# A change to a kernel

A Trainium2 kernel in raw Bass. Each change is traced through the code before it is run; then its result is given, and at the end why.

## The inputs

From the reference program:

~~~python
D_MODEL = 1024
BATCH = 1
SEQ = 256
DEPTH = 2
N_A_LAYERS = DEPTH // 2
N_B_LAYERS = DEPTH - N_A_LAYERS
CONV_WIDTH = 3
SB_HEADS = 16
SB_HEAD_DIM = D_MODEL // SB_HEADS
Q_BLOCK = 128
PEER_HEADS = 8
PEER_N_KEYS = 128
PEER_N_EXPERTS = PEER_N_KEYS * PEER_N_KEYS
PEER_KEY_DIM = 128
PEER_QUERY_DIM = 2 * PEER_KEY_DIM
PEER_TOPK = 16
TOKEN_CHUNK = 128
RMS_EPS = 1e-6
kernel_name = "yoco_shortconv_stickbreaking_peer"
_drawn_inputs = setup_inputs
def setup_inputs(seed: int = 0) -> dict:
    key = jax.random.key(seed)
    ks = jax.random.split(key, 16)
    D = D_MODEL
    f32 = jnp.float32
    nrm = lambda k, shape, s: jax.random.normal(k, shape, f32) * s
    return {
        "x": nrm(ks[0], (BATCH, SEQ, D), 1.0),
        "norm_mix": 1.0 + nrm(ks[1], (DEPTH, D), 0.02),
        "norm_ffn": 1.0 + nrm(ks[2], (DEPTH, D), 0.02),
        "conv_w_in": nrm(ks[3], (N_A_LAYERS, D, 3 * D), D ** -0.5),
        "conv_kernel": nrm(ks[4], (N_A_LAYERS, CONV_WIDTH, D), CONV_WIDTH ** -0.5),
        "conv_w_out": nrm(ks[5], (N_A_LAYERS, D, D), D ** -0.5),
        "norm_kv": 1.0 + nrm(ks[6], (D,), 0.02),
        "w_kv": nrm(ks[7], (D, 2 * SB_HEADS * SB_HEAD_DIM), D ** -0.5),
        "attn_w_q": nrm(ks[8], (N_B_LAYERS, D, SB_HEADS * SB_HEAD_DIM), D ** -0.5),
        "attn_w_o": nrm(ks[9], (N_B_LAYERS, SB_HEADS * SB_HEAD_DIM, D), D ** -0.5),
        "peer_w_query": nrm(ks[10], (DEPTH, D, PEER_HEADS * PEER_QUERY_DIM), D ** -0.5),
        "peer_subkeys": nrm(ks[11], (DEPTH, PEER_HEADS, 2, PEER_N_KEYS, PEER_KEY_DIM), PEER_KEY_DIM ** -0.5),
        "peer_u": nrm(ks[12], (DEPTH, PEER_N_EXPERTS, D), D ** -0.5),
        "peer_v": nrm(ks[13], (DEPTH, PEER_N_EXPERTS, D), PEER_HEADS ** -0.5),
        "norm_final": 1.0 + nrm(ks[14], (D,), 0.02),
    }
def setup_inputs(seed=0):
    import zlib
    import numpy as np
    out = dict(_drawn_inputs(seed))
    spreads = {}
    factors = {'norm_kv': 3.89, 'norm_final': 2.877}
    for name, (base, spread) in spreads.items():
        noise = np.random.default_rng([zlib.crc32(name.encode()), seed]).standard_normal(out[name].shape)
        drawn = base * np.exp(spread * noise) if base else spread * noise
        out[name] = __import__('jax').numpy.asarray(drawn.astype(out[name].dtype))
    for name, factor in factors.items():
        out[name] = (out[name] * factor).astype(out[name].dtype)
    return out
~~~

## The kernel

This version passes the check below. Parts that the changes do not touch are left out, as marked.

~~~python
from contextlib import ExitStack
import concourse.bass as bass
from concourse import mybir
F32 = mybir.dt.float32
U32 = mybir.dt.uint32
ALU = mybir.AluOpType
ACT = mybir.ActivationFunctionType
AX_X = mybir.AxisListType.X
P = 128
EPS = 1e-6
FOUND = -3.0e38
MASKED = -1.0e4
# ... lines 13 to 17 left out
GROUP = 8
def trunk(nc, x, norm_mix, norm_ffn, conv_w_in, conv_kernel, conv_w_out, norm_kv, w_kv,
          attn_w_q, attn_w_o, peer_w_query, peer_subkeys, peer_u, peer_v, norm_final, out):
    _, T, D = x.shape
    LAYERS, HEADS, _, KEYS, KD = peer_subkeys.shape
    EXPERTS = peer_u.shape[1]
    TAPS = conv_kernel.shape[1]
    CH = T // P
    KT = D // P
    TOPK = 16
    DH = 64
    PAIRS = D // (2 * DH)
    NH = CH * HEADS
    STEPS = LAYERS * NH
    GROUPS = TOPK // GROUP
    assert (CH, KEYS, KD, COLS) == (2, P, P, 2 * P) and GROUPS == 2 and D == PAIRS * P and KT == PAIRS
    W_EARLY = (U_SLOTS + V_SLOTS) // 2
    assert U_SLOTS == GROUP and V_SLOTS == GROUP and TAPS == 3 and LAYERS == 2
    NB = D // COLS
    TAIL_PE = (8, 9, 10, 12)
    TAIL_DVE = (11, 13, 14)
    BY_PE = GROUP - 1
    PE_ROWS = GROUPS * BY_PE
    SLOTS = HEADS * GROUPS
    fills, FILL = [], {}
    turn = {"block": [0, 1], "side": [2, 3]}
    def fill(by, bank, *name):
        if bank in turn:
            turn[bank].reverse()
            bank = turn[bank][1]
        FILL[name] = len(fills)
        fills.append((by, bank))
    PARTS = ((2, "act"), (1, "dve"), (0, "dve"))
    LATER = [1, 2, 3, 0]
    def fills_of_conv(c, j, parts=PARTS):
        for part, by in parts:
            fill(by, "block", "conv", c, j, part)
    def fills_of_query(layer, c, hd):
        fill("act", "block", "query", layer, c, hd)
        fill("act", "side", "score", layer, c, hd)
    RAW_PARTS = tuple((part, "dve") for part, _ in PARTS)
    TURNED_AT = {0: 0, 2: 1}
    fill("act", 0, "vectors")
    for j in range(NB):
        if j in TURNED_AT:
            for half in range(2):
                fill("dve", "side", "turn", "mix0", TURNED_AT[j], half)
        fills_of_conv(0, j, RAW_PARTS[:1])
        if j == 0:
            fill("act", "side", "factor")
        fills_of_conv(0, j, RAW_PARTS[1:])
    fill("act", 2, "turn", "ffn0", 0, 0)
    fill("act", 3, "subkeys", 0, 0)
    fill("act", 1, "subkeys", 0, 1)
    fill("act", 0, "turn", "ffn0", 0, 1)
    fill("act", 2, "query", 0, 0, 0)
    fill("act", 3, "subkeys", 0, 2)
    fill("act", 1, "score", 0, 0, 0)
    fill("act", 0, "subkeys", 0, 3)
    for j, at in ((LATER[0], (0, 1, 0)), (LATER[1], (2, 3, 2)), (LATER[2], (1, 0, 1))):
        for (part, by), bank in zip(PARTS, at):
            fill(by, bank, "conv", 1, j, part)
# ... lines 80 to 86 stand in the diff
    for t in range(SLOTS):
        if t - 1 in ASKED:
            fill("act", "side", "score", 0, *ASKED[t - 1])
        if t in ASKED:
            fill("act", "block", "query", 0, *ASKED[t])
        if t == 0:
# ... lines 93 to 106 stand in the diff
    for asked in LAST_ASKED:
        fill("act", "block", "query", 0, *asked)
    halves, HALF = [], {}
    def half_block(*name):
        HALF[name] = len(halves)
        halves.append(name)
    def fills_of_pair(c, m, bank):
        half_block("queries", c, m)
        fill("act", bank, "queries", c, m)
    def fills_of_scoring(c, m, bank):
        fill("act", bank, "scoring", c, m)
    def fills_of_logits(c, j):
        for e in range(2):
            fill("dve", 2 + e, "z", c, j, e)
    PAIRS_OF_HEADS = HEADS // 2
    PAIR_ORDER = ((0, 1, 2, 3), (2, 3, 0, 1))
    assert NB == 4 and SLOTS == 16 and PAIRS_OF_HEADS == 4
    for c in range(CH):
        for half in range(2):
            fill("dve", 2 + half, "turn", "kv", c, half)
        if c == 0:
            for i, asked in enumerate(LAST_ASKED):
                fill("act", 2 + i, "score", 0, *asked)
        fill("act", 0, "key", c, 0)
        fill("act", 1, "qry", c, 0)
        fills_of_logits(c, 0)
        half_block("values", c, c)
        fill("act", 0, "values", c, c)
        fill("act", 1, "key", c, 1)
        if c == 0:
            fill("act", 0, "qry", c, 1)
            half_block("keys", c)
            fill("act", 1, "keys", c)
            fill("act", 0, "heads", c, 0)
            fills_of_logits(c, 1)
            half_block("qrys", c)
            fill("act", 0, "qrys", c)
            half_block("values", c, 1)
            fill("act", 0, "heads", c, 1)
            fills_of_logits(c, 2)
            fill("act", 1, "values", c, 1)
        else:
            half_block("values", c, 0)
            fill("act", 0, "values", c, 0)
            fill("act", 1, "qry", c, 1)
            fill("act", 0, "heads", c, 0)
            fills_of_logits(c, 1)
            half_block("keys", c)
            fill("act", 1, "keys", c)
            half_block("qrys", c)
            fills_of_pair(0, 2, 1)
            fills_of_scoring(0, 2, 1)
            fill("act", 0, "qrys", c)
            fill("act", 1, "heads", c, 1)
            fills_of_logits(c, 2)
        if c == 0:
            fill("act", 1, "subkeys", 1, 0)
        else:
            fills_of_pair(0, 3, 1)
        fill("act", 0, "heads", c, 2)
        fills_of_logits(c, 3)
        if c == 0:
# ... lines 169 to 177 left out
        for half in range(2):
# ... lines 179 to 182 left out
        for half in range(2):
# ... lines 184 to 211 left out
    for q in range(NB):
        stream_whole(conv_w_out[0], q * COLS, ("out0", q // 2), "out0", q)
# ... lines 214 to 290 left out
    NORM_ORDER = [("mix0", 0), ("mix0", 1), ("ffn0", 0), ("ffn0", 1), ("kv", 0), ("ffn1", 0), ("kv", 1), ("ffn1", 1),
                  ("final", 0), ("final", 1)]
    with ExitStack() as ctx:
# ... lines 294 to 359 left out
        for half in (scores[:, HEADS:, :], scores[:, :HEADS, :]):
# ... lines 361 to 430 left out
        def wait_input(eng, norm, c):
            if norm == "mix0":
                eng.wait_ge(x_loaded[c], 16)
            elif norm == "ffn0":
                wait_read(eng, "out0", 1)
# ... lines 436 to 540 left out
        def _(pe):
# ... lines 542 to 619 left out
            def out_half(c, half):
                bank = take("out0", half) if c else sums[:, half, :]
                for q in range(2):
                    last = to_tokens(bank[:, q * COLS:(q + 1) * COLS], weights_of("out0", 2 * half + q),
                                     gatedT[:, :, c * P:(c + 1) * P], last_group=(c == 0 and half + q == 0))
                last.then_inc(bank_done if c else out_done, 1)
# ... lines 626 to 635 left out
            def first_query():
                bank, w = take("query", 0, 0, 0), weights_of("query", 0, 0)
                for kh in range(2):
                    wait_read(pe, "turn", "ffn0", 0, kh)
# ... lines 640 to 742 left out
            def mixer_slot(c, t):
                if t == 0:
                    if c == 0:
                        score(0, *ASKED[SLOTS - 1])
# ... lines 747 to 821 left out
                    out_block(c, 0)
                    out_block(c, 1)
                if t == 11:
                    wait_read(pe, "heads", c, 3)
                    out_block(c, 2)
                    out_block(c, 3)
                    if c == 0:
                        spread_gain(c)
                if t == 12:
                    transpose_norm("ffn1", c)
                    wait_read(pe, "turn", "ffn1", c, 1)
                    query_pair(c, 0)
                if t == 13:
                    score_pair(c, 0)
                    if c == 1:
                        spread_gain(c)
                if t == 14:
                    query_pair(c, 1)
                if t == 15:
                    score_pair(c, 1)
            pe.wait_ge(consts, 5)
            for n in (4, 4):
                nc.tensor.matmul(sums[:, 0, 0:n * P], minus1[:], minus1[:].unsqueeze(1).to_broadcast([P, n, P]), start=True, stop=True)
            pe.wait_ge(consts, 10)
            pe.wait_ge(vec_loaded, 16 * 3)
            bank = take("vectors")
            nc.tensor.transpose(bank[:, 0:48], vec_rows[0:48, :], ident[0:48, 0:48]).then_inc(bank_done, 1)
            def conv_group(c, j, parts=PARTS, second_half_of=None):
                for part, _ in parts:
                    to_features(take("conv", c, j, part), weights_of("conv", j, part), xT[:, :, c * P:(c + 1) * P], P, second_half_of)
            pe.wait_ge(x_loaded[0], 16)
            for half in range(2):
                transpose_half("mix0", 0, half, h[:, 0, :])
            wait_read(pe, "turn", "mix0", 0, 0)
            conv_group(0, 0, RAW_PARTS[:1], ("turn", "mix0", 0, 1))
            pe.wait_ge(normed, normed_count("mix0", 0))
            nc.tensor.matmul(take("factor")[:, 0:P], minus1[:], factor_diag, start=True, stop=True).then_inc(bank_done, 1)
            conv_group(0, 0, RAW_PARTS[1:])
            pe.wait_ge(gains_loaded, 16 * 3)
            for half in range(2):
                spread_half(xn_near[:, half, :], 8, half).then_inc(gain_spread, 1)
            for j in range(1, NB):
                if j in TURNED_AT:
                    transpose_norm("mix0", TURNED_AT[j])
                conv_group(0, j)
            for half in range(2):
                out_half(0, half)
            pe.wait_ge(scaled, 1)
            transpose_half("ffn0", 0, 0, xn)
            transpose_subkeys(0, [0, 1])
            pe.wait_ge(scaled, 2)
            transpose_half("ffn0", 0, 1, xn)
            first_query()
            transpose_subkeys(0, [2])
            score(0, 0, 0)
            transpose_subkeys(0, [3])
            wait_read(pe, "turn", "mix0", 1, 1)
            for j in LATER[:3]:
                conv_group(1, j)
            query(0, 0, 1)
            score(0, 0, 1)
            for t in range(SLOTS):
# ... lines 884 to 890 stand in the diff
                if t == 0:
# ... lines 892 to 906 stand in the diff
                    n = HEADS * (1 + c) + t // GROUPS
                    if c == 1 and t == 6:
                        score_pair(0, 2)
                    combine(n, n % 2, t % GROUPS)
                    mixer_slot(c, t)
            first = (STEPS - HEADS) // 2
            combine(2 * first, 0, 0)
            query_pair(1, 2)
            combine(2 * first, 0, 1)
            score_pair(1, 2)
            query_pair(1, 3)
            combine(2 * first + 1, 1, 0)
            score_pair(1, 3)
            combine(2 * first + 1, 1, 1)
            with pe.Fori(first + 1, STEPS // 2 - 1) as i:
                combine_pair(i)
            for g in range(GROUPS):
                combine(STEPS - 2, 0, g)
            combine(STEPS - 1, 1, 0)
            combine_tail(STEPS - 1)
            assert taken[0] == len(fills) and halved[0] == len(halves)
        @block.scalar
        def _(act):
            steps = [0]
            def own(ins):
                ins.then_inc(act_step, 1)
                steps[0] += 1
                act.wait_ge(act_step, steps[0])
            read_last = [-1]
            def read(name, dst, view=lambda bank: bank, scale=1.0):
                n = FILL[name]
                assert fills[n][0] == "act" and n > read_last[0], name
                read_last[0] = n
                act.wait_ge(bank_done, n + 1)
                nc.scalar.activation(dst, view(banks[:, fills[n][1], :]), ACT.Copy, scale=scale).then_inc(bank_read["act"], 1)
            def by_tokens(bank):
                return bank.rearrange("p (k t) -> p k t", t=P)
            def norm_sums(norm, c):
                wait_input(act, norm, c)
                nc.scalar.activation(normed_at(norm, c), h[:, c, :], ACT.Square, accum_out=stat[:, 0, c:c + 1]).then_inc(squares, 1)
                estimate(norm, c)
            def turned_subkeys(layer, quarters=range(2 * HEADS // 4)):
                for j in quarters:
                    read(("subkeys", layer, j), subT[:, 4 * j:4 * j + 4, :], by_tokens)
            def turned_half(norm, c, half, dst):
                read(("turn", norm, c, half), dst[:, 4 * half:4 * half + 4, :], by_tokens)
            def turned_norm(norm, c, dst):
                for half in range(2):
                    turned_half(norm, c, half, dst)
            def estimate(norm, c):
                act.wait_ge(means, normed_count(norm, c))
                own(nc.scalar.activation(stat[:, 2, c:c + 1], stat[:, 1, c:c + 1], ACT.Ln))
                nc.scalar.activation(stat[:, 3, c:c + 1], stat[:, 2, c:c + 1], ACT.Exp, scale=-0.5).then_inc(estimates, 1)
            last_in_slot = [None, None]
            def queries(layer, c, hd):
                if (c, hd) in QUERY_SLOT:
                    slot = QUERY_SLOT[c, hd]
                    if last_in_slot[slot]:
                        wait_filled(act, *last_in_slot[slot])
                    last_in_slot[slot] = ("score", layer, c, hd)
                read(("query", layer, c, hd), query_at(layer, c, hd),
                     lambda bank: bank[:, 0:2 * P].rearrange("p (s t) -> p s t", s=2))
            def scored(layer, c, hd):
                if c == 0:
                    act.wait_ge(normed, normed_count("ffn0", 0))
# ... lines 972 to 1028 left out
            def gain_made(c):
                act.wait_ge(normed, normed_count(*(("ffn0", 1), ("ffn1", 1))[c]))
# ... lines 1031 to 1049 left out
            def mixer_slot(c, t):
                if t == 0:
                    nc.scalar.preload_act_table_set("natural_log_exp_and_others")
                    norm_sums("kv", c)
                    if c == 0:
                        queries(0, *ASKED[SLOTS - 1])
                if t == 1 and c == 0:
                    scored(0, *ASKED[SLOTS - 1])
# ... lines 1058 to 1107 left out
                        gain_made(c)
                    nc.scalar.preload_act_table_set("natural_log_exp_and_others")
                    norm_sums("ffn1", c)
                    turned_norm("ffn1", c, ffnT)
                if t == 13:
                    pair_queried(c, 0)
                if t == 14 and c == 1:
                    gain_made(c)
                if t == 15:
                    pair_queried(c, 1)
            act.dma_start(vec_rows[6 * KT:7 * KT, :], norm_ffn[1].rearrange("(k p) -> k p", p=P)).then_inc(gains_loaded, 16)
            act.dma_start(vec_rows[7 * KT:8 * KT, :], norm_final.rearrange("(k p) -> k p", p=P)).then_inc(gains_loaded, 16)
            act.dma_start(vec_rows[8 * KT:9 * KT, :], norm_ffn[0].rearrange("(k p) -> k p", p=P)).then_inc(gains_loaded, 16)
            nc.scalar.preload_act_table_set("natural_log_exp_and_others")
            wait_input(act, "mix0", 0)
            nc.scalar.activation(value[:, 0, :], h[:, 0, :], ACT.Square, accum_out=stat[:, 0, 0:1]).then_inc(squares, 1)
            act.wait_ge(consts, 10)
            read(("vectors",), vecs[:, :], lambda bank: bank[:, 0:48])
            estimate("mix0", 0)
            wait_filled(act, "factor")
            nc.scalar.activation(factor_sq, bank_of("factor")[:, 0:P], ACT.Square)
            read(("factor",), factor, lambda bank: bank[:, 0:P], scale=-1.0)
            norm_sums("mix0", 1)
            def conv_group(c, j):
                read(("conv", c, j, 2), conv_h[:, j % 2, :, c * P:(c + 1) * P],
                     lambda bank: bank[:, 0:2 * P].rearrange("p (s t) -> p s t", s=2))
            def half_squares(half):
                act.wait_ge(out_added, half + 1)
                if half:
                    act.wait_ge(half_squared, 1)
                nc.scalar.activation(find[:, :], h[:, 0, half * 512:(half + 1) * 512], ACT.Square,
                                     accum_out=stat[:, 5 * half, 0:1]).then_inc(squares if half else half_squared, 1)
            half_squares(0)
            turned_half("ffn0", 0, 0, xT[:, :, 0:P])
            turned_subkeys(0, [0, 1])
            half_squares(1)
            turned_half("ffn0", 0, 1, xT[:, :, 0:P])
            estimate("ffn0", 0)
            queries(0, 0, 0)
            turned_subkeys(0, [2])
            scored(0, 0, 0)
            turned_subkeys(0, [3])
            for j in LATER[:2]:
                conv_group(1, j)
            gates(0, 0)
            wait_read(act, "conv", 1, LATER[0], 1)
            conv_group(1, LATER[2])
            wait_filled(act, "conv", 1, LATER[2], 1)
            weigh(0, 0, 0)
            queries(0, 0, 1)
            scored(0, 0, 1)
            move_query()
            wait_read(act, "conv", 1, LATER[1], 1)
            conv_group(1, LATER[3])
            for t in range(SLOTS):
                n, g = t // GROUPS, t % GROUPS
                if t == 2:
                    queries(0, *AT_ONCE)
                    scored(0, *AT_ONCE)
                if t - 2 in ASKED:
                    scored(0, *ASKED[t - 2])
                if t > 0:
# ... lines 1170 to 1180 stand in the diff
                    norm_sums("ffn0", 1)
            for c in range(CH):
                for t in range(SLOTS):
                    n = HEADS * (1 + c) + t // GROUPS
                    if c == 1 and t == 0:
                        pair_scored(0, 1)
                    fetch_first(c, t)
                    weigh(n, n % 2, t % GROUPS)
                    if t % GROUPS == 0:
                        gates(n + 1, 1 - n % 2)
                    mixer_slot(c, t)
            first = (STEPS - HEADS) // 2
            pair_scored(1, 1)
            weigh(2 * first, 0, 0)
            gates(2 * first + 1, 1)
            nc.scalar.preload_act_table_set("natural_log_exp_and_others")
            norm_sums("final", 0)
            weigh(2 * first, 0, 1)
            pair_queried(1, 2)
            pair_scored(1, 2)
            weigh(2 * first + 1, 1, 0)
            gates(2 * first + 2, 0)
            pair_queried(1, 3)
            weigh(2 * first + 1, 1, 1)
            pair_scored(1, 3)
            with act.Fori(first + 1, STEPS // 2 - 1) as i:
                weigh_pair(i)
            weigh_pair(STEPS // 2 - 1, last=True)
            nc.scalar.preload_act_table_set("natural_log_exp_and_others")
            for half in range(2):
                cols = slice(half * D // 2, (half + 1) * D // 2)
                act.wait_ge(stream_ready, half + 1)
                nc.scalar.activation(u_row[0][:, cols], h[:, 1, cols], ACT.Square, accum_out=stat[:, 0, half:half + 1]).then_inc(squares, 1)
            act.wait_ge(means, normed_count("final", 1))
            own(nc.scalar.activation(stat[:, 2, 1:2], stat[:, 1, 1:2], ACT.Ln))
            nc.scalar.activation(stat[:, 3, 1:2], stat[:, 2, 1:2], ACT.Exp, scale=-0.5).then_inc(estimates, 1)
        @block.vector
        def _(dve):
            done = [0]
            NEAR = [("ffn0", 0), ("ffn0", 1), ("ffn1", 0), ("ffn1", 1)]
            done_near = [0]
            def mark(ins):
                ins.then_inc(dve_step, 1)
                done[0] = done[0] + 1
                return done[0]
            def need(value):
                dve.wait_ge(dve_step, value)
            def need_apart(value):
                need(value)
                if not isinstance(value, int):
                    dve.sem_inc(search_clear, 1)
            def mean_square(norm, c):
                dve.wait_ge(squares, normed_count(norm, c))
                nc.vector.tensor_scalar(stat[:, 1, c:c + 1], stat[:, 0, c:c + 1], 1.0 / D, EPS, ALU.mult, ALU.add).then_inc(means, 1)
            def refined(norm, c):
                mean, y, r, t = (stat[:, q, c:c + 1] for q in (1, 3, 4, 5))
                dve.wait_ge(estimates, normed_count(norm, c))
                need(mark(nc.vector.tensor_tensor(t, y, y, ALU.mult)))
                need(mark(nc.vector.tensor_tensor(t, t, mean, ALU.mult)))
                need(mark(nc.vector.tensor_scalar(t, t, -0.5, 1.5, ALU.mult, ALU.add)))
                return nc.vector.tensor_tensor(r, y, t, ALU.mult)
            def norm_stream(norm, c):
                mean_square(norm, c)
                need(mark(refined(norm, c)))
                r = stat[:, 4, c:c + 1]
                if norm in ("mix0", "kv"):
                    nc.vector.tensor_scalar(normed_at(norm, c), h[:, c, :], r, None, ALU.mult).then_inc(normed, 1)
                else:
                    by = gain
                    if norm == "ffn0":
                        wait_read(dve, "gain0", 1)
                    else:
                        wait_read(dve, "gain", norm == "final", 1)
                    nc.vector.scalar_tensor_tensor(out=xn[:, :], in0=h[:, c, :], scalar=r, in1=by,
                                                   op0=ALU.mult, op1=ALU.mult).then_inc(normed, 1)
            def turned_norm(norm, c, outs):
                for half in range(2):
                    wait_filled(dve, "turn", norm, c, half)
                    for t, (dst, col) in enumerate(outs):
                        g = vecs[:, col + 4 * half:col + 4 * half + 4].unsqueeze(2).to_broadcast([P, 4, P])
# ... lines 1261 to 1268 stand in the diff
                        nc.vector.tensor_tensor(at, sums[:, half, :], at, ALU.add).then_inc(out_added, 1)
                        dve.wait_ge(gain_spread, 2)
                        dve.wait_ge(out_added, half + 1)
                        nc.vector.tensor_tensor(xn[:, half * 512:(half + 1) * 512], at, xn_near[:, half, :], ALU.mult).then_inc(scaled, 1)
                    else:
                        wait_filled(dve, "out0", half)
                        nc.vector.tensor_tensor(at, bank_of("out0", half), at, ALU.add).then_inc(bank_read["dve"], 1)
            def top16(values, indices, src, scratch, start):
                need_apart(start)
                a = mark(nc.vector.max(values[:, 0:8], src))
                need_apart(a)
                r = mark(nc.vector.match_replace(scratch, values[:, 0:8], src, FOUND))
                mark(nc.vector.max_index(indices[:, 0:8], values[:, 0:8], src))
                need_apart(r)
                b = mark(nc.vector.max(values[:, 8:16], scratch))
                need_apart(b)
                return mark(nc.vector.max_index(indices[:, 8:16], values[:, 8:16], scratch))
            def first_experts():
                s = mark(nc.vector.tensor_copy(srch, score_at(0, 0)))
                for p in range(2):
                    e = top16(side_v[:, p, :], side_i[:, p, :], srch[:, p * KEYS:(p + 1) * KEYS],
                              srch2[:, p * KEYS:(p + 1) * KEYS], s)
                need(e)
                need(mark(nc.vector.tensor_tensor(cand.rearrange("p (a b) -> p a b", b=TOPK),
                                                  side_v[:, 0, :].unsqueeze(2).to_broadcast([P, TOPK, TOPK]),
                                                  side_v[:, 1, :].unsqueeze(1).to_broadcast([P, TOPK, TOPK]), ALU.add)))
                few = cand.rearrange("p (a k j) -> p a k j", a=2, j=TOPK)
                for part in range(2):
                    ks = slice(part * GROUP, (part + 1) * GROUP)
                    src = cand2 if part else cand
                    if part:
                        nc.vector.max(top[0][:, ks], src).then_inc(top_ready, 1)
                        dve.wait_ge(top_ready, 1)
                    else:
                        need(mark(nc.vector.max(top[0][:, ks], src)))
                        r = mark(nc.vector.match_replace(cand2, top[0][:, ks], cand, FOUND))
                    need(mark(nc.vector.max_index(cand_i[:, ks], top[0][:, ks], src)))
                    if part == 0:
                        need(r)
                        mark(nc.vector.tensor_scalar(negmax[:, 0:1], top[0][:, 0:1], -1.0, None, ALU.mult))
                    mark(nc.vector.tensor_scalar(digit[:, 0, ks], cand_i[:, ks], 4, None, ALU.logical_shift_right))
                    need(mark(nc.vector.tensor_scalar(digit[:, 1, ks], cand_i[:, ks], TOPK - 1, None, ALU.bitwise_and)))
                    need(mark(nc.vector.tensor_tensor(few, digit[:, :, ks].unsqueeze(3).to_broadcast([P, 2, GROUP, TOPK]),
                                                      iota[:].unsqueeze(1).unsqueeze(1).to_broadcast([P, 2, GROUP, TOPK]), ALU.is_equal)))
                    need(mark(nc.vector.tensor_tensor(few, few, side_i[:].unsqueeze(2).to_broadcast([P, 2, GROUP, TOPK]), ALU.mult)))
                    need(mark(nc.vector.tensor_reduce(picked[:, :, ks], few, AX_X, ALU.add)))
                    need(mark(nc.vector.scalar_tensor_tensor(out=expert_f[:, ks], in0=picked[:, 0, ks], scalar=float(KEYS),
                                                             in1=picked[:, 1, ks], op0=ALU.mult, op1=ALU.add)))
                    nc.vector.tensor_scalar(expert[0][:, ks], expert_f[:, ks], 0.0, None, ALU.add).then_inc(expert_ready, 1)
            def find_experts(n, at, b, layer):
                src = score_at(0, 1) if isinstance(n, int) and n == 1 else scores[:, bass.ds(at, 1), :].rearrange("p a k -> p (a k)")
                s = mark(nc.vector.tensor_copy(srch, src))
                for p in range(2):
                    e = top16(side_v[:, p, :], side_i[:, p, :], srch[:, p * KEYS:(p + 1) * KEYS],
                              srch2[:, p * KEYS:(p + 1) * KEYS], s)
                need(e)
                c = mark(nc.vector.tensor_tensor(cand.rearrange("p (a b) -> p a b", b=TOPK),
                                                 side_v[:, 0, :].unsqueeze(2).to_broadcast([P, TOPK, TOPK]),
                                                 side_v[:, 1, :].unsqueeze(1).to_broadcast([P, TOPK, TOPK]), ALU.add))
                e = top16(top[b][:], cand_i[:], cand, cand2, c)
                need(e)
                nc.vector.tensor_scalar(negmax[:, b:b + 1], top[b][:, 0:1], -1.0, None, ALU.mult).then_inc(top_ready, 1)
# ... lines 1331 to 1347 left out
            def near(c):
# ... lines 1349 to 1353 left out
                if norm == ("ffn0", 0):
# ... lines 1355 to 1440 left out
            def mixer_slot(c, t):
                if t == 0:
                    norm_stream("kv", c)
# ... lines 1444 to 1451 left out
                if t == 12:
# ... lines 1453 to 1456 left out
                    norm_stream("ffn1", c)
# ... lines 1458 to 1463 left out
            nc.vector.tensor_scalar(factor_diag, ident[:], stat[:, 4, 0:1], None, ALU.mult).then_inc(normed, 1)
            def conv_group(c, j):
                at, n = slice(c * P, (c + 1) * P), P
                u, y = conv_u[:, j % 2], conv_y[:, j % 2, :, at]
                c_bank, b_bank = (bank_of("conv", c, j, part)[:, 0:2 * n].rearrange("p (s t) -> p s t", s=2) for part in (1, 0))
                if c == 0:
                    wait_read(dve, "factor")
                    wait_filled(dve, "conv", c, j, 2)
                    nc.vector.tensor_tensor(conv_h[:, j % 2, :, at], bank_of("conv", c, j, 2)[:, 0:2 * n].rearrange("p (s t) -> p s t", s=2),
                                            factor_sq.unsqueeze(1).to_broadcast([P, 2, P]), ALU.mult).then_inc(bank_read["dve"], 1)
                wait_read(dve, "conv", c, j, 2)
                wait_filled(dve, "conv", c, j, 1)
                nc.vector.tensor_tensor(u[:, :, TAPS - 1 + at.start:TAPS - 1 + at.stop], c_bank, conv_h[:, j % 2, :, at],
                                        ALU.mult).then_inc(bank_read["dve"], 1)
                wait_read(dve, "conv", c, j, 1)
                if c == 0:
                    mark(nc.vector.tensor_copy(conv_halo[:, j], u[:, :, P:P + TAPS - 1]))
                elif c == 1:
                    need(mark(nc.vector.tensor_copy(u[:, :, P:P + TAPS - 1], conv_halo[:, j])))
                written = [0, 0]
                for i in range(TAPS):
                    for s in range(2):
                        src = u[:, s, at.start + i:at.stop + i]
                        tap = vecs[:, (3 + i) * KT + 2 * j + s:(3 + i) * KT + 2 * j + s + 1]
                        if i == 0:
                            written[s] = mark(nc.vector.tensor_scalar(y[:, s, :], src, tap, None, ALU.mult))
                        else:
                            need(written[s])
                            written[s] = mark(nc.vector.scalar_tensor_tensor(out=y[:, s, :], in0=src, scalar=tap, in1=y[:, s, :],
                                                                             op0=ALU.mult, op1=ALU.add))
                need(written[1])
                if c == 0:
                    need(mark(nc.vector.tensor_tensor(y, y, factor.unsqueeze(1).to_broadcast([P, 2, P]), ALU.mult)))
                wait_filled(dve, "conv", c, j, 0)
                nc.vector.tensor_tensor(gatedT[:, 2 * j:2 * j + 2, at], b_bank, y, ALU.mult).then_inc(bank_read["dve"], 1)
            for j in range(NB):
                if j + 1 in TURNED_AT:
                    norm_stream("mix0", TURNED_AT[j + 1])
                conv_group(0, j)
                if j + 1 in TURNED_AT:
                    turned_norm("mix0", TURNED_AT[j + 1], [(xT[:, :, P:T], 0)])
            add_mixer(0)
            dve.wait_ge(half_squared, 1)
            need(mark(nc.vector.tensor_scalar(stat[:, 1, 0:1], stat[:, 0, 0:1], 1.0 / D, EPS, ALU.mult, ALU.add)))
            dve.wait_ge(squares, normed_count("ffn0", 0))
            nc.vector.scalar_tensor_tensor(out=stat[:, 1, 0:1], in0=stat[:, 5, 0:1], scalar=1.0 / D, in1=stat[:, 1, 0:1],
                                           op0=ALU.mult, op1=ALU.add).then_inc(means, 1)
            refined("ffn0", 0).then_inc(normed, 1)
            wait_read(dve, "score", 0, 0, 0)
            first_experts()
            near(0)
            dot_group(0, 0, 0, range(4))
            conv_group(1, LATER[0])
            dot_group(0, 0, 0, range(4, GROUP))
            coefficients(0, 0, 0)
            conv_group(1, LATER[1])
            conv_group(1, LATER[2])
            wait_read(dve, "score", 0, 0, 1)
            find_experts(1, 1, 1, 0)
            second_group(0, 0, 0)
            conv_group(1, LATER[3])
            for n in range(1, HEADS):
# ... lines 1526 to 1535 stand in the diff
                for t in range(SLOTS):
                    hd = t // GROUPS
                    n = HEADS * (1 + c) + hd
                    b = n % 2
                    if t % GROUPS == 0:
                        if hd + 1 < HEADS:
                            step(n, b, chunk, n + 1 - NH * c, c,
                                 scored=("scoring", 0, (hd + 1) // 2) if c else ("score", 0, 1, hd + 1))
                        else:
                            step(n, b, chunk, n + 1 - NH, 1, scored=("scoring", c, 0))
                    else:
                        second_group(n, b, chunk)
                    mixer_slot(c, t)
            first = (STEPS - HEADS) // 2
            step(2 * first, 0, 1, HEADS + 1, 1, scored=("scoring", 1, 0))
            norm_stream("final", 0)
            second_group(2 * first, 0, 1)
            step(2 * first + 1, 1, 1, HEADS + 2, 1, scored=("scoring", 1, 1))
            second_group(2 * first + 1, 1, 1)
            looped_pairs(first + 1, STEPS // 2 - 1, per, 1, 1)
            expert_pair(STEPS // 2 - 1, 1, 1, last=True)
            last = STEPS - 1
            dve.wait_ge(coef_ready, GROUPS * STEPS + 1)
            dve.wait_ge(v_added, GROUPS * STEPS - 1)
            halves_of_d = [slice(half * D // 2, (half + 1) * D // 2) for half in range(2)]
            for k, cols in [(k, slice(0, D)) for k in TAIL_DVE] + [(TOPK - 1, halves_of_d[0])]:
                j = k % V_SLOTS
                dve.wait_ge(v_landed[j], 16 * (GROUPS * last + 2))
                need(mark(nc.vector.scalar_tensor_tensor(out=h[:, 1, cols], in0=v_row[j][:, cols], scalar=coef[1][:, k:k + 1],
                                                         in1=h[:, 1, cols], op0=ALU.mult, op1=ALU.add)))
            for half, cols in enumerate(halves_of_d):
                dve.wait_ge(v_used, PE_ROWS * last + BY_PE + len(TAIL_PE) + half)
                nc.vector.tensor_tensor(h[:, 1, cols], sums[:, half, :], h[:, 1, cols], ALU.add).then_inc(stream_ready, 1)
            mean, y, r, t = (stat[:, q, 1:2] for q in (1, 3, 4, 5))
            dve.wait_ge(stored, 16)
            dve.wait_ge(stream_ready, 1)
            by_gain = mark(nc.vector.tensor_tensor(xn[:, halves_of_d[0]], h[:, 1, halves_of_d[0]], gain[:, halves_of_d[0]], ALU.mult))
            count = normed_count("final", 1)
            dve.wait_ge(squares, count)
            need(mark(nc.vector.tensor_scalar(mean, stat[:, 0, 0:1], 1.0 / D, EPS, ALU.mult, ALU.add)))
            dve.wait_ge(squares, count + 1)
            nc.vector.scalar_tensor_tensor(out=mean, in0=stat[:, 0, 1:2], scalar=1.0 / D, in1=mean,
                                           op0=ALU.mult, op1=ALU.add).then_inc(means, 1)
            dve.wait_ge(estimates, count)
            need(mark(nc.vector.tensor_tensor(t, y, y, ALU.mult)))
            need(mark(nc.vector.tensor_tensor(t, t, mean, ALU.mult)))
            need(mark(nc.vector.tensor_scalar(t, t, -0.5, 1.5, ALU.mult, ALU.add)))
            need(mark(nc.vector.tensor_tensor(r, y, t, ALU.mult)))
            need(by_gain)
            nc.vector.tensor_scalar(xn[:, halves_of_d[0]], xn[:, halves_of_d[0]], r, None, ALU.mult).then_inc(normed, 1)
            dve.wait_ge(stream_ready, 2)
            nc.vector.scalar_tensor_tensor(out=xn[:, halves_of_d[1]], in0=h[:, 1, halves_of_d[1]], scalar=r,
                                           in1=gain[:, halves_of_d[1]], op0=ALU.mult, op1=ALU.mult).then_inc(normed, 1)
_INS = ["x", "norm_mix", "norm_ffn", "conv_w_in", "conv_kernel", "conv_w_out", "norm_kv", "w_kv", "attn_w_q",
        "attn_w_o", "peer_w_query", "peer_subkeys", "peer_u", "peer_v", "norm_final"]
def kernel(**inputs):
    import numpy as _np
    import concourse.bacc as _bacc
    from concourse import mybir as _mybir
    from concourse.bass_utils import run_bass_kernel_spmd as _run
    nc = _bacc.Bacc("TRN2", target_bir_lowering=False, num_devices=1)
    arrays, args = {}, []
# ... lines 1598 to 1606 left out
~~~

## The check

Each version is built for the chip and then run in the instruction-level simulator with its race detector on. The run must end, and the outputs must be finite and agree with the reference within bounds. A version can fail by a data race, a semaphore race, a deadlock, NaN or inf, wrong values, a read of memory that it has not written, or a refusal by the build. The simulator fills memory that was never written with NaN and refuses most reads of bytes that still belong to an earlier tile. The race detector takes semaphore waits and drains, with what follows from them, as order. Queue order serves between TensorE's matmuls and transposes, except in the row-tile case below; on another engine it does not order a compute instruction's write after an earlier compute instruction's read, whatever the distance. It also counts as data races, when nothing orders them, two engines on one PSUM bank and 32-partition quadrant, reads included; two matmuls from different row tiles of one tiling mode into one bank and quadrant; and two Pool instructions in which different Q7 cores both read or both write the same 16 partitions, the cores being counted from each operand's start partition. A wait on an engine's compute instruction covers its earlier compute instructions. Most reads of SBUF or PSUM bytes last written under another tensor's name are refused, padding included.

## Change 1, to the kernel above

~~~diff
--- before.py
+++ after.py
@@ -80,7 +80,7 @@
     fill("act", 2, "query", 0, 0, 1)
     fill("act", 3, "score", 0, 0, 1)
     AT_ONCE = (0, 2)
-    ASKED = {2: (0, 3), 4: (0, 4), 5: (1, 0), 6: (0, 5), 7: (1, 1), 8: (0, 6), 9: (1, 2), 10: (0, 7),
+    ASKED = {2: (0, 3), 4: (0, 4), 5: (0, 5), 6: (1, 0), 7: (1, 1), 8: (0, 6), 9: (1, 2), 10: (0, 7),
              11: (1, 3), 13: (1, 4), 15: (1, 5)}
     LAST_ASKED = [(1, 6), (1, 7)]
     QUERY_SLOT = {asked: i % 2 for i, asked in enumerate([AT_ONCE] + [ASKED[t] for t in sorted(ASKED)] + LAST_ASKED)}
@@ -93,14 +93,14 @@
             fills_of_conv(1, LATER[3])
         if t == 1:
             fill("act", "block", "query", 0, *AT_ONCE)
-        if t in (1, 2):
-            fill("dve", "side", "out0", t - 1)
+        if t in (2, 3):
+            fill("dve", "side", "out0", t - 2)
         if t == 1:
             fill("act", "side", "score", 0, *AT_ONCE)
-        if t == 2:
+        if t == 3:
             for half in range(2):
                 fill("act", "side", "gain0", half)
-        if t == 4:
+        if t == 5:
             for half in range(2):
                 fill("act", "side", "turn", "ffn0", 1, half)
     fill("act", "side", "score", 0, *ASKED[SLOTS - 1])
@@ -884,7 +884,7 @@
                 combine(t // GROUPS, (t // GROUPS) % 2, t % GROUPS)
                 if t - 1 in ASKED:
                     score(0, *ASKED[t - 1])
-                if t == 5:
+                if t == 6:
                     wait_read(pe, "turn", "ffn0", 1, 1)
                 if t in ASKED:
                     query(0, *ASKED[t])
@@ -892,15 +892,15 @@
                     conv_group(1, LATER[3])
                 if t == 1:
                     query(0, *AT_ONCE)
-                if t in (1, 2):
+                if t in (2, 3):
                     wait_read(pe, "conv", 1, LATER[-1], 0)
-                    out_half(1, t - 1)
+                    out_half(1, t - 2)
                 if t == 1:
                     score(0, *AT_ONCE)
-                if t == 2:
+                if t == 3:
                     for half in range(2):
                         spread_half(take("gain0", half), 8, half).then_inc(bank_done, 1)
-                if t == 4:
+                if t == 5:
                     transpose_norm("ffn0", 1)
             for c in range(CH):
                 for t in range(SLOTS):
@@ -1170,11 +1170,11 @@
                     weigh(n, n % 2, g)
                 if t - 1 in ASKED:
                     queries(0, *ASKED[t - 1])
-                if t == 5:
+                if t == 6:
                     turned_norm("ffn0", 1, xT[:, :, P:T])
                 if g == 0:
                     gates(n + 1, 1 - n % 2)
-                if t == 3:
+                if t == 4:
                     first_gain_made()
                     nc.scalar.preload_act_table_set("natural_log_exp_and_others")
                     act.wait_ge(dot_done, TOPK)
@@ -1261,8 +1261,8 @@
                         ins = nc.vector.tensor_tensor(dst[:, 4 * half:4 * half + 4, :],
                                                       bank_of("turn", norm, c, half).rearrange("p (k t) -> p k t", t=P), g, ALU.mult)
                     ins.then_inc(bank_read["dve"], 1)
-            def add_mixer(c):
-                for half in range(2):
+            def add_mixer(c, halves=range(2)):
+                for half in halves:
                     at = h[:, c, half * 512:(half + 1) * 512]
                     if c == 0:
                         dve.wait_ge(out_done, half + 1)
@@ -1526,10 +1526,12 @@
                 if n > 1:
                     before = done[0]
                 step(n, n % 2, 0, n + 1, 0, scored=("score", 0, *((0, n + 1) if n + 1 < HEADS else (1, 0))))
+                if n == 2:
+                    add_mixer(1, [1])
+                    norm_stream("ffn0", 1)
                 second_group(n, n % 2, 0)
                 if n == 1:
-                    add_mixer(1)
-                    norm_stream("ffn0", 1)
+                    add_mixer(1, [0])
             per = 2 * (done[0] - before)
             for c in range(CH):
                 chunk = 1 - c
~~~

### Trace

1. The hunks, in order.
- `ASKED`: (0, 5) moves to slot 5 and (1, 0) to slot 6. This touches query and score fills, and `QUERY_SLOT`.
- Fill table: `out0` halves move from t=1,2 to t=2,3, `gain0` from t=2 to t=3, and `turn ffn0 1` from t=4 to t=5. These use the side banks 2 and 3.
- TensorE: the wait on the turned halves moves from t=5 to t=6, and `out_half`, `spread_half` and `transpose_norm` shift like the fills.
- ScalarE: `turned_norm` moves from t=5 to t=6; `first_gain_made` and `norm_sums("ffn0", 1)` move from t=3 to t=4.
- VectorE: `add_mixer` gets `halves`. Half 0 stays after `second_group(1)`; half 1 and `norm_stream` go between `step(2)` and `second_group(2)`.

2. Does TensorE take banks in the order of the fill table? Fills by slot:
- t=1: query (0,2), score (0,2)
- t=2: query (0,3), out0 0
- t=3: score (0,3), out0 1, gain0 0 and 1
- t=4: query (0,4)
- t=5: score (0,4), query (0,5), turn 0 and 1
- t=6: score (0,5), query (1,0)
- t=7: score (1,0), query (1,1)

The TensorE loop has the same order of ifs: score, query, `query(0, *AT_ONCE)`, `out_half`, score of `AT_ONCE`, gain0, transpose. The sequences agree.

3. ScalarE's `read` asserts `n > read_last[0]`. Its reads by slot:
- t=2: query and score (0,2)
- t=3: query (0,3)
- t=4: score (0,3), then gain0
- t=5: query (0,4)
- t=6: score (0,4), query (0,5), turn 0 and 1
- t=7: score (0,5), query (1,0)
- t=8: score (1,0), query (1,1)

Each matches the fill order, so the assertion holds. VectorE's fills here are out0 0 then out0 1, after the conv parts of t=0 and before the `kv` turns; its reads follow that order and `bank_read["dve"]` counts correctly.

4. Does reordering break `QUERY_SLOT`? The list is rebuilt from sorted `ASKED`: (0,2)→0, (0,3)→1, (0,4)→0, (0,5)→1, (1,0)→0. ScalarE's `queries` runs in that order, and `wait_filled(act, *last_in_slot[slot])` names the previous score of the slot. For (1,0) that is score (0,4), issued by TensorE at t=5, before query (1,0) at t=6. Consistent.

5. Side banks alternate; call them A and B: score (0,2) A, out0 0 B, score (0,3) A, out0 1 B, gain0 0 A, gain0 1 B, score (0,4) A, turn 0 B, turn 1 A, score (0,5) B. A take needs the bank's earlier reader. Can these waits make a cycle?
- out0 1 needs out0 0 read, by `add_mixer(1, [0])` after `second_group(1)`. TensorE's `combine(1, 1, 1)` at t=3 already depends on that group's dots through `weigh`. No cycle.
- gain0 0 needs score (0,3) read, the first ScalarE work of t=4. ScalarE's t=3 needs query (0,3), issued at t=2, and the group (1,1) coefficients. No cycle.
- gain0 1 needs out0 1 read, which now comes after `step(2)`. TensorE stands at t=3 with `combine(1, 1, 1)` issued and `combine(2, 0, 0)` not.

6. So, can `step(2)` need `combine(2, 0, 0)`? It needs score (0,3), which ScalarE reads at the top of t=4, and the `u` rows of group (2,0), whose slots are freed by the dots of group (1,1). The combine of (2,0) itself uses weights from `step(2)`'s dots. The body of `step` is left out. In the earlier layout TensorE could not take gain0 1, before `combine(1, 1, 1)`, until `second_group(1)` was past; this is the same relation one group later. The printed lines show no wait back to TensorE's t=4.

7. ScalarE at t=4 runs `weigh(2, 0, 0)`, `gates(3, 1)`, then `first_gain_made`, then `norm_sums`. The first two need `step(2)`, and `weigh` also `combine(1, 1, 1)`; gain0 needs step 5's chain; `wait_input` needs out0 1 read, after `step(2)`. `estimate` waits for `means`, which VectorE gives in `norm_stream` right after `add_mixer(1, [1])`, on receiving `squares`. VectorE waits there for `estimates` and gain0 1, both supplied without `second_group(2)`. The loop closes; `kv` at mixer slot t=0 has the same step-then-norm form.

8. TensorE t=5: `combine(2, 0, 1)` needs `second_group(2)`, after the norm. turn 0 (B) needs gain0 1 read at ScalarE t=4; turn 1 (A) needs score (0,4) read at the top of ScalarE t=6. ScalarE reaches that after `weigh(2, 0, 1)` and query (0,4). At t=6 ScalarE's `weigh(3, 1, 0)` needs `step(3)`, which wants score (0,4), just read. Then query (0,5), issued before the transposes, then the turns. TensorE's t=6 score (0,5) needs turn 0 read; its `combine(3, 1, 0)` needs that weigh and the group's `v` rows. No cycle.

9. Deadlines: `step(4)` wants score (0,5), read at ScalarE t=7, one slot before `weigh` of t=8. `step(7)` wants score (1,0), read at t=8. Query (1,0) reads the chunk 1 `xT` written at ScalarE t=6; `wait_read(pe, "turn", "ffn0", 1, 1)` at t=6 stands before it. Query (0,5) at t=5 uses chunk 0, so it may precede that wait.

10. Races on `h[:, 1]` and `stat`. Half 0 is written after `second_group(1)`, half 1 after `step(2)`. ScalarE's Square waits for out0 1 read, which covers the earlier VectorE write. `norm_stream` reads `h` only after `squares`. The Square's scratch target is left out, but its guards remain: `dot_done` at 16, and VectorE's stream is past `step(2)` and stopped on `squares`, so its dots cannot overlap the write. The Trainium skill says an engine-attached semaphore update fires on completion, which serves these waits. Rewriting `xn` follows `gain0` and the same norm chain.

11. Counts: `per` uses `before` of n=7, the last trip, so marks added at n=2 stay outside it. `NORM_ORDER` is unchanged and ("ffn0", 1) still precedes ("kv", 0). Side and block fill totals are unchanged, so later alternations keep their parity.

12. Weight streams: `stream_whole(..., ("out0", q // 2), ...)` ties slot release to the out0 fills. Query (0,3) now precedes out0 0, and query (0,5) precedes query (1,0). If head 3's weights were loaded into an out0 slot, TensorE would wait forever. The slot order is left out, so no failure follows from printed lines.

13. Weighing: fill, read and bank orders agree, and the norm exchange has its waits. The riskiest new dependency is gain0 1 on out0 1 after `step(2)`; on the printed lines it closes because `step(2)` is fed by score (0,3) and earlier groups. A residual hang lies in the unseen stream slots. The forecast is a pass.

Verdict before the run: it passes the check (chance of passing: 77 in 100).

### Result

The version passed the check. It also gave the right result on a Trainium2 chip.

## Why change 1 passed

A near version deadlocked:

~~~text
DeadlockException: Deadlock detected!
simulate(): machine quiescent with 11 timeline(s) still parked — deadlock:
  Core 0: ACT waits for DVE, DVE waits for ACT.
  The program has branches, so an instruction said to be still to come may never run.
  Core 0: ACT is stuck at I-4830 (Activation, kernel.py:982): dot_done (Sem161) is 32 and must be >= 40. DVE I-6717 (TensorScalarPtr, kernel.py:1372) would add 1, but comes 7 instructions after I-6704, where DVE is stuck; 447 more instructions would add to it.
[cut]
~~~

From that version to this one:

~~~diff
--- before.py
+++ after.py
@@ -1262,6 +1262,6 @@
                                                       bank_of("turn", norm, c, half).rearrange("p (k t) -> p k t", t=P), g, ALU.mult)
                     ins.then_inc(bank_read["dve"], 1)
-            def add_mixer(c):
-                for half in range(2):
+            def add_mixer(c, halves=range(2)):
+                for half in halves:
                     at = h[:, c, half * 512:(half + 1) * 512]
                     if c == 0:
@@ -1527,8 +1527,10 @@
                     before = done[0]
                 step(n, n % 2, 0, n + 1, 0, scored=("score", 0, *((0, n + 1) if n + 1 < HEADS else (1, 0))))
+                if n == 2:
+                    add_mixer(1, [1])
+                    norm_stream("ffn0", 1)
                 second_group(n, n % 2, 0)
                 if n == 1:
-                    add_mixer(1)
-                    norm_stream("ffn0", 1)
+                    add_mixer(1, [0])
             per = 2 * (done[0] - before)
             for c in range(CH):
~~~

The risky point is the norm exchange for ("ffn0", 1). At t=4 ScalarE runs `weigh(n, n % 2, g)` for head 2, group 0 before `norm_sums("ffn0", 1)`. VectorE's `norm_stream` first waits in `mean_square` on `squares`, which that `norm_sums` raises. So VectorE must issue group (2,0)'s dots before that wait.

Moving `add_mixer(1, [1])` and `norm_stream("ffn0", 1)` behind `step(n, n % 2, 0, n + 1, 0, ...)` at n=2 does this.

The near version kept both calls after `second_group(1)`. Its message fits: ACT needs `dot_done` >= 40, five groups of 8, and it stands at 32, four groups. The next increment lies in VectorE instructions after the one where VectorE is stuck. That stuck instruction is likely the `squares` wait of `norm_stream`; the message names only "DVE waits for ACT".

Before the change, `norm_sums` ran at t=3 behind `weigh(1, 1, 1)`, which 32 dots satisfy, so the norm after `second_group(1)` was safe. The rule is from the code and the message: each engine queue runs in order, so two waits that each need a later instruction of the other queue never end. The body of `step` is left out; the pass and the message support that it holds those dots. The chip result is a separate pass.

The trace in hindsight. The forecast was right. Step 7 decided it: ScalarE's `weigh(2, 0, 0)` needs `step(2)`, which VectorE now issues before waiting for `squares`. Step 5 supplied the other half, that TensorE's `gain0` 1 at t=3 waits for out0 1, read after `step(2)`.

The recounted fills, reads, side banks, query slots and head deadlines agree with the code.

Step 6 rested on the left-out body of `step`, step 10 on the unseen Square target, and step 12 left the weight-stream slots open. The pass settles these for the simulator: no hang or race arose. The chip run separately gave the right result.

To carry over. When a producer such as `norm_sums` moves behind a later `weigh`, check that the other engine issues that group's dots before its wait on the producer. Count the semaphore at that point, here 32 against 40.
